# A change to a kernel

A Trainium2 kernel in Tile. Each change is traced through the code before it is run; then its result is given, and at the end why.

## The inputs

From the reference program:

~~~python
D_MODEL = 1024
BATCH = 1
SEQ = 1024
DEPTH = 1
MIX_WIDTH = D_MODEL
DA_HEADS = 4
DA_QK_DIM = 64
DA_V_DIM = 2 * DA_QK_DIM
DA_WIDTH = DA_HEADS * DA_V_DIM
RET_HEADS = 4
RET_QK_DIM = 64
RET_V_DIM = 2 * RET_QK_DIM
RET_WIDTH = RET_HEADS * RET_V_DIM
Q_BLOCK = 128
RET_CHUNK = 128
EPS = 1e-6
DA_Q_COLS = DA_HEADS * 2 * DA_QK_DIM
DA_K_COLS = DA_HEADS * 2 * DA_QK_DIM
DA_V_COLS = DA_WIDTH
DA_G_COLS = DA_WIDTH
RET_Q_COLS = RET_HEADS * RET_QK_DIM
RET_K_COLS = RET_HEADS * RET_QK_DIM
RET_V_COLS = RET_WIDTH
RET_G_COLS = RET_WIDTH
IN_WIDTH = DA_Q_COLS + DA_K_COLS + DA_V_COLS + DA_G_COLS + RET_Q_COLS + RET_K_COLS + RET_V_COLS + RET_G_COLS
kernel_name = "hymba_diffattn_retention_encoder"
_drawn_inputs = setup_inputs
def setup_inputs(seed: int = 0) -> dict:
    key = jax.random.key(seed)
    ks = jax.random.split(key, 14)
    x = jax.random.normal(ks[0], (BATCH, SEQ, D_MODEL), jnp.float32)
    norm_w = 1.0 + 0.02 * jax.random.normal(ks[1], (DEPTH, D_MODEL), jnp.float32)
    w_in = jax.random.normal(ks[2], (DEPTH, D_MODEL, IN_WIDTH), jnp.float32) * D_MODEL ** -0.5
    q_norm_w = 1.0 + 0.02 * jax.random.normal(ks[3], (DEPTH, DA_QK_DIM), jnp.float32)
    k_norm_w = 1.0 + 0.02 * jax.random.normal(ks[4], (DEPTH, DA_QK_DIM), jnp.float32)
    lambda_q1 = 0.1 * jax.random.normal(ks[5], (DEPTH, DA_QK_DIM), jnp.float32)
    lambda_k1 = 0.1 * jax.random.normal(ks[6], (DEPTH, DA_QK_DIM), jnp.float32)
    lambda_q2 = 0.1 * jax.random.normal(ks[7], (DEPTH, DA_QK_DIM), jnp.float32)
    lambda_k2 = 0.1 * jax.random.normal(ks[8], (DEPTH, DA_QK_DIM), jnp.float32)
    subln_w = 1.0 + 0.02 * jax.random.normal(ks[9], (DEPTH, DA_V_DIM), jnp.float32)
    gamma = 1.0 - 2.0 ** (-5.0 - jnp.arange(RET_HEADS, dtype=jnp.float32))
    base_logit = jnp.log(gamma) - jnp.log1p(-gamma)
    ret_decay_fwd = base_logit[None] + 0.1 * jax.random.normal(ks[10], (DEPTH, RET_HEADS), jnp.float32)
    ret_decay_bwd = base_logit[None] + 0.1 * jax.random.normal(ks[11], (DEPTH, RET_HEADS), jnp.float32)
    w_out = jax.random.normal(ks[12], (DEPTH, MIX_WIDTH, D_MODEL), jnp.float32) * (MIX_WIDTH ** -0.5) / math.sqrt(2.0 * DEPTH)
    return {"x": x, "norm_w": norm_w, "w_in": w_in, "q_norm_w": q_norm_w, "k_norm_w": k_norm_w,
            "lambda_q1": lambda_q1, "lambda_k1": lambda_k1, "lambda_q2": lambda_q2, "lambda_k2": lambda_k2,
            "subln_w": subln_w, "ret_decay_fwd": ret_decay_fwd, "ret_decay_bwd": ret_decay_bwd, "w_out": w_out}
def setup_inputs(seed=0):
    import zlib
    import numpy as np
    out = dict(_drawn_inputs(seed))
    spreads = {}
    factors = {'norm_w': 3.496,
     'q_norm_w': 8.0,
     'k_norm_w': 8.0,
     'lambda_q1': 8.0,
     'lambda_k1': 2.858,
     'lambda_q2': 4.231,
     'lambda_k2': 6.495,
     'subln_w': 8.0}
    for name, (base, spread) in spreads.items():
        noise = np.random.default_rng([zlib.crc32(name.encode()), seed]).standard_normal(out[name].shape)
        drawn = base * np.exp(spread * noise) if base else spread * noise
        out[name] = __import__('jax').numpy.asarray(drawn.astype(out[name].dtype))
    for name, factor in factors.items():
        out[name] = (out[name] * factor).astype(out[name].dtype)
    return out
~~~

## The kernel

This version passes the check below.

~~~python
from contextlib import ExitStack
import concourse.bass as bass
import concourse.tile as tile
from concourse import mybir
from concourse._compat import with_exitstack
F32 = mybir.dt.float32
F32R = mybir.dt.float32r
F16 = mybir.dt.float16
AF = mybir.ActivationFunctionType
ALU = mybir.AluOpType
AX = mybir.AxisListType
P = 128
S = 1024
D = 1024
NT = S // P
ND = D // P
H = 4
EPS = 1e-6
LAM_INIT = 0.2
SLOPES = [2.0 ** (-8.0 * (i + 1) / H) for i in range(H)]
DW = 1920
HI = 2500
HIW = 600
HIX = 900
HIG = 400
HIR = 700
HIK = 1500
OFF = 2500
PVD = 2
WARM = 16
BB = 36
WRAW = 6
RING = ("w0", "w0", "w0", "w0", "w1", "w1", "w1", "w1")
WB = {"w0": 4, "w1": 4}
LOOK = 2
EORDER = (4, 5, 6, 7, 0, 1, 2, 3)
FILL = (2, 1, 1, 2, 1, 1, 2, 1, 1, 2, 1, 1, 0, 0, 0, 0)
@with_exitstack
def kernel_body(
    ctx: ExitStack,
    tc: tile.TileContext,
    x: bass.AP,
    xT: bass.AP,
    w_a: bass.AP,
    w_r: bass.AP,
    w_g: bass.AP,
    w_o: bass.AP,
    vecs: bass.AP,
    lams: bass.AP,
    decay: bass.AP,
    dist: bass.AP,
    tab: bass.AP,
    out: bass.AP,
):
    nc = tc.nc
    PSUM = bass.MemoryType.PSUM
    DRAM = bass.MemoryType.DRAM
    V = nc.vector
    const = ctx.enter_context(tc.tile_pool(name="const", bufs=1))
    dram = ctx.enter_context(tc.tile_pool(name="dram", bufs=1, space=DRAM))
    psum = ctx.enter_context(tc.tile_pool(name="psum", bufs=1, space=PSUM))
    pool = ctx.enter_context(tc.tile_pool(name="pool", bufs=1))
    small = ctx.enter_context(tc.tile_pool(name="small", bufs=4))
    def ps_tile(tag, bufs):
        return psum.tile([P, 512], F32, tag=tag, name=tag, bufs=bufs)
    def ps_s():
        return psum.tile([P, 2, 512], F32, tag="s", name="s", bufs=2)
    def ps_t():
        return ps_tile("t", 2)
    def ps_p():
        return ps_tile("p", 1)
    def ps_o():
        return ps_tile("o", 1)
    def big(shape, dt=F32, name="b"):
        return pool.tile(shape, dt, tag="b", name=name, bufs=BB)
    vec_sb = const.tile([P, 16], F32, name="vec_sb")
    nc.sync.dma_start(out=vec_sb, in_=vecs)
    nw = vec_sb[:, 0:8]
    nnw = const.tile([P, 8], F32, name="nnw")
    V.tensor_scalar(out=nnw, in0=nw, scalar1=-1.0, scalar2=None, op0=ALU.mult)
    id_sb = const.tile([P, P + 2], F32, name="id_sb")
    ident = id_sb[:, 0:P]
    dist_sb = const.tile([P, DW], F16, name="dist_sb")
    dec_sb = const.tile([P, 8], F32, name="dec_sb")
    mhalf = const.tile([P, 16], F32, name="mhalf")
    nc.gpsimd.memset(mhalf, -0.5)
    rx = const.tile([P, NT], F32, name="rx")
    rx2 = const.tile([P, NT], F32, name="rx2")
    rx64 = const.tile([P, NT], F32, name="rx64")
    ssx = const.tile([P, NT], F32, name="ssx")
    wq = const.tile([P, H], F32, name="wq")
    sub8 = const.tile([P, 1], F32, name="sub8")
    nlam = const.tile([P, 1], F32, name="nlam")
    dmat = const.tile([P, H, P], F32, name="dmat")
    xi = const.tile([P, 2, 2, P], F32, name="xi")
    zk = const.tile([P, 2 * H], F32, name="zk")
    cdec = const.tile([P, 8], F32, name="cdec")
    rx_d = dram.tile([NT, P], F32, name="rx_d")
    f_d = [dram.tile([NT, P], F32, name=f"f_d{e}") for e in range(8)]
    o_d = [dram.tile([P, S], F32, name=f"o_d{e}") for e in range(8)]
    r_d = [[dram.tile([P, 4, 512], F32, name=f"r_d{p}{g}") for g in range(2)] for p in range(2)]
    g_d = [dram.tile([P, S], F32, name=f"g_d{e}") for e in range(8)]
    qkv_d = [[dram.tile([P, 4, 384], F32, name=f"qkv_d{h}{g}") for g in range(2)] for h in range(H)]
    pending = []
    def later(n, go):
        pending.append([n, go])
    def tick():
        for p in pending:
            p[0] -= 1
        while any(p[0] <= 0 for p in pending):
            k = next(i for i, p in enumerate(pending) if p[0] <= 0)
            pending.pop(k)[1]()
    def drain():
        while pending:
            tick()
    def run(gen):
        for _ in gen:
            pass
    X = {}
    xr = {}
    def load_x(kd, half):
        if kd not in xr:
            xr[kd] = big([P, S], name="xr")
        cs = slice(half * 512, (half + 1) * 512)
        nc.sync.dma_start(out=xr[kd][:, cs], in_=xT[kd * P:(kd + 1) * P, cs])
    def split_x(name, j, src, scale=None):
        t = big([P, 2, 512], F32R, name="x" + name)
        if scale is None:
            nc.scalar.copy(out=t[:, 0], in_=src)
            V.tensor_tensor(out=t[:, 1], in0=src, in1=t[:, 0].bitcast(F32), op=ALU.subtract)
        else:
            nc.scalar.activation(out=t[:, 0], in_=src, func=AF.Copy, scale=scale)
            V.scalar_tensor_tensor(out=t[:, 1], in0=src, scalar=scale, in1=t[:, 0].bitcast(F32), op0=ALU.mult,
                                   op1=ALU.subtract)
        X[name, j] = t
    lo, hi = slice(0, 512), slice(512, 1024)
    def make_x(name, j):
        k, m = j, 4 + j
        a, b = nw[:, k:k + 1], nw[:, m:m + 1]
        if name == "11":
            load_x(k, 0)
            split_x(name, j, xr[k][:, lo], a)
        elif name == "12":
            load_x(m, 0)
            split_x(name, j, xr[m][:, lo], b)
        elif name == "s3":
            load_x(k, 1)
            V.tensor_tensor(out=xr[k][:, lo], in0=xr[k][:, lo], in1=xr[k][:, hi], op=ALU.subtract)
            split_x(name, j, xr[k][:, lo], a)
        elif name == "s2":
            load_x(m, 1)
            nc.scalar.activation(out=xr[m][:, hi], in_=xr[m][:, hi], func=AF.Copy, scale=b)
            V.scalar_tensor_tensor(out=xr[k][:, hi], in0=xr[k][:, hi], scalar=a, in1=xr[m][:, hi], op0=ALU.mult,
                                   op1=ALU.add)
            V.scalar_tensor_tensor(out=xr[k][:, lo], in0=xr[k][:, lo], scalar=nnw[:, k:k + 1], in1=xr[m][:, hi],
                                   op0=ALU.mult, op1=ALU.add)
            split_x(name, j, xr[k][:, lo])
            V.scalar_tensor_tensor(out=xr[m][:, lo], in0=xr[m][:, lo], scalar=b, in1=xr[k][:, lo], op0=ALU.mult,
                                   op1=ALU.subtract)
        elif name == "s1":
            split_x(name, j, xr[k][:, hi])
        elif name == "22":
            split_x(name, j, xr[m][:, hi])
        elif name == "s4":
            split_x(name, j, xr[m][:, lo])
    slot = [0]
    def split_w(src, n):
        tag = RING[slot[0] % len(RING)]
        slot[0] += 1
        hl = pool.tile([P, 2, 512], F32R, tag=tag, name="whl", bufs=WB[tag])[:, :, :n]
        nc.scalar.copy(out=hl[:, 0], in_=src)
        nc.gpsimd.tensor_tensor(out=hl[:, 1], in0=src, in1=hl[:, 0].bitcast(F32), op=ALU.subtract)
        return hl
    def raw_w(src, n):
        r = pool.tile([P, 512], F32, tag="wraw", name="wraw", bufs=WRAW)[:, :n]
        nc.sync.dma_start(out=r, in_=src)
        return r
    def q_tile(shape, dt=F32, name="q"):
        return pool.tile(shape, dt, tag="q", name=name, bufs=4)
    FACTORS = (("11", "11"), ("12", "21"), ("s3", "t3"), ("s2", "t2"), ("s1", "t1"), ("22", "t4"), ("s4", "22"))
    FIRST, NEXT, LAST = (0, 1, 2, 3, 6, 4, 5), (0, 2, 1, 3, 6, 4, 5), (2, 3, 4, 5, 6, 0, 1)
    Q = {"11": 0, "12": 1, "21": 2, "22": 3}
    C11, C12, C21, C22 = (0, 0), (0, 1), (1, 0), (1, 1)
    EARLY = {0: ((C12, None),), 1: ((C11, C12),), 2: ((C21, C12),), 3: ((C12, C12), (C21, C21)),
             4: ((C22, C21), (C12, C12)), 5: ((C21, C21),), 6: ((C12, C12),)}
    LATE = {2: ((C21, None),), 3: ((C12, None), (C21, C21)), 4: ((C22, C21), (C12, C12)), 5: ((C21, C21),),
            6: ((C12, C12),), 0: ((C11, None), (C12, C12), (C22, C22), (C21, C21)), 1: ((C11, C11),)}
    DONE_EARLY = {1: (C11,), 4: (C22, C12), 5: (C21,)}
    DONE_LATE = {0: (C12, C22, C21), 1: (C11,)}
    def strassen(ws, n, bank, done, order):
        first, last = order is FIRST, order is LAST
        G = nc.gpsimd if first else V
        chain = {}
        C = {}
        def make_w(name, j):
            load = lambda q: raw_w(ws[Q[q], j], n)
            if name in Q:
                return split_w(load(name), n)
            if name == "t3":
                chain[j] = q_tile([P, 512], name="tc")[:, :n]
                a, b = load("22"), load("12")
                G.tensor_tensor(out=chain[j], in0=a, in1=b, op=ALU.subtract)
                return split_w(chain[j], n)
            if name == "t2":
                a = load("11")
                G.tensor_tensor(out=chain[j], in0=chain[j], in1=a, op=ALU.add)
                return split_w(chain[j], n)
            if name == "t4":
                a = load("21")
                G.tensor_tensor(out=chain[j], in0=a, in1=chain[j], op=ALU.subtract)
                return split_w(chain[j], n)
            a, b = load("12"), load("11")
            G.tensor_tensor(out=a, in0=a, in1=b, op=ALU.subtract)
            return split_w(a, n)
        def finish(i, tp, one, both):
            for q, base in (LATE if last else EARLY)[i]:
                if (q, tp) not in C:
                    C[q, tp] = big([P, 2, n], name="c")
                o = C[q, tp]
                parts = [(o, both[:, :, :n], base and C[base, tp])] if both is not None else [
                    (o[:, u], one[u][:, :n], base and C[base, tp][:, u]) for u in range(2)]
                for to, ps, frm in parts:
                    if frm is None:
                        nc.scalar.copy(out=to, in_=ps)
                    else:
                        V.tensor_tensor(out=to, in0=ps, in1=frm, op=ALU.add)
            for q in (DONE_LATE if last else DONE_EARLY).get(i, ()):
                done(*q, tp, C[q, tp])
        for at, i in enumerate(order):
            xn, wn = FACTORS[i]
            wt = []
            with tc.high_priority(HIX if first else HIW):
                for j in range(4):
                    if first:
                        make_x(xn, j)
                    wt.append(make_w(wn, j))
            xs = [X[xn, j] for j in range(4)]
            def mm(ps, j, t, part):
                ts = slice(t * P, (t + 1) * P)
                ps = ps[:, :n]
                if part == 0:
                    nc.tensor.matmul(ps, xs[j][:, 0, ts], wt[j][:, 0], start=(j == 0), stop=False)
                    nc.tensor.matmul(ps, xs[j][:, 1, ts], wt[j][:, 0], start=False, stop=False)
                else:
                    nc.tensor.matmul(ps, xs[j][:, 0, ts], wt[j][:, 1], start=False, stop=(j == 3))
            if first and at < 3:
                pss = [bank() for _ in range(2)]
                for j in range(4):
                    for t in range(4):
                        mm(pss[t // 2][0][t % 2], j, t, 0)
                        mm(pss[t // 2][0][t % 2], j, t, 1)
                with tc.high_priority(HI):
                    for tp in range(2):
                        finish(i, tp, *pss[tp])
            else:
                for tp in range(2):
                    one, both = bank()
                    for u in range(2):
                        for part in (0, 1):
                            for j in range(4):
                                mm(one[u], j, 2 * tp + u, part)
                    with tc.high_priority(HI):
                        finish(i, tp, one, both)
            tick()
    def load_consts():
        nc.sync.dma_start(out=id_sb, in_=tab[:, 0:P + 2])
        nc.sync.dma_start(out=dec_sb, in_=decay.partition_broadcast(P))
        nc.sync.dma_start(out=dist_sb, in_=dist)
    def token_rms():
        for t in range(NT):
            xt = big([P, S], name="xt")
            nc.sync.dma_start(out=xt, in_=x[t * P:(t + 1) * P, :])
            nc.scalar.activation(out=xt, in_=xt, func=AF.Square, accum_out=ssx[:, t:t + 1])
        G = nc.gpsimd
        G.tensor_scalar(out=rx, in0=ssx, scalar1=1.0 / D, scalar2=EPS, op0=ALU.mult, op1=ALU.add)
        G.tensor_tensor(out=rx, in0=rx, in1=mhalf[:, 0:NT], op=ALU.pow)
        G.tensor_tensor(out=rx2, in0=rx, in1=rx, op=ALU.mult)
        G.tensor_scalar(out=rx64, in0=rx2, scalar1=1.0 / 64, scalar2=None, op0=ALU.mult)
    def small_setup():
        tab_sb = big([P, 4 * P + 2], name="tab_sb")
        nc.sync.dma_start(out=tab_sb, in_=tab[:, P + 2:5 * P + 4])
        t_up, t_dn, t_n1, t_nr = (tab_sb[:, i * P:(i + 1) * P] for i in range(4))
        t_zf, t_zb = tab_sb[:, 4 * P:4 * P + 1], tab_sb[:, 4 * P + 1:4 * P + 2]
        lam_sb = big([P, 256], name="lam_sb")
        nc.sync.dma_start(out=lam_sb, in_=lams.partition_broadcast(P))
        l3 = small.tile([P, 2], F32, name="l3", bufs=1)
        lj = pool.tile([P, 2, 64], F32, tag="osb", name="lj", bufs=3)
        lv = lam_sb.rearrange("p (a b c) -> p a b c", a=2, b=2)
        nc.vector.tensor_tensor(out=lj, in0=lv[:, :, 0, :], in1=lv[:, :, 1, :], op=ALU.mult)
        nc.vector.tensor_reduce(out=l3, in_=lj, axis=AX.X, op=ALU.add)
        le = small.tile([P, 2], F32, name="le", bufs=1)
        nc.scalar.activation(out=le, in_=l3, func=AF.Exp)
        nc.gpsimd.tensor_tensor(out=nlam, in0=le[:, 1:2], in1=le[:, 0:1], op=ALU.subtract)
        nc.gpsimd.tensor_scalar(out=nlam, in0=nlam, scalar1=-LAM_INIT, scalar2=None, op0=ALU.add)
        wqk = small.tile([P, 1], F32, name="wqk", bufs=1)
        nc.gpsimd.tensor_tensor(out=wqk, in0=vec_sb[:, 8:9], in1=vec_sb[:, 9:10], op=ALU.mult)
        for h in range(H):
            nc.gpsimd.tensor_scalar(out=wq[:, h:h + 1], in0=wqk, scalar1=0.125 / SLOPES[h], scalar2=None,
                                    op0=ALU.mult)
        nc.gpsimd.tensor_scalar(out=sub8, in0=vec_sb[:, 10:11], scalar1=1.0 - LAM_INIT, scalar2=None, op0=ALU.mult)
        sm = lambda n: small.tile([P, 8], F32, name=n, bufs=1)
        ng, mn, y, z, z2, ac, lg = sm("ng"), sm("mn"), sm("y"), sm("z"), sm("z2"), sm("ac"), sm("lg")
        V.tensor_scalar(out=ng, in0=dec_sb, scalar1=-1.0, scalar2=None, op0=ALU.mult)
        V.tensor_tensor(out=ng, in0=ng, in1=dec_sb, op=ALU.min)
        nc.scalar.activation(out=y, in_=ng, func=AF.Exp)
        V.tensor_scalar(out=mn, in0=dec_sb, scalar1=0.0, scalar2=None, op0=ALU.min)
        V.tensor_scalar(out=z, in0=y, scalar1=2.0, scalar2=None, op0=ALU.add)
        V.reciprocal(out=z, in_=z)
        V.tensor_tensor(out=z, in0=z, in1=y, op=ALU.mult)
        V.tensor_tensor(out=z2, in0=z, in1=z, op=ALU.mult)
        NS = 9
        V.tensor_scalar(out=ac, in0=z2, scalar1=-2.0 / (2 * NS + 1), scalar2=-2.0 / (2 * NS - 1), op0=ALU.mult,
                        op1=ALU.add)
        for k in range(NS - 2, -1, -1):
            V.tensor_tensor(out=ac, in0=ac, in1=z2, op=ALU.mult)
            V.tensor_scalar(out=ac, in0=ac, scalar1=-2.0 / (2 * k + 1), scalar2=None, op0=ALU.add)
        V.tensor_tensor(out=ac, in0=ac, in1=z, op=ALU.mult)
        V.tensor_tensor(out=lg, in0=mn, in1=ac, op=ALU.add)
        nc.scalar.activation(out=cdec, in_=lg, func=AF.Exp, scale=float(P))
        zz = small.tile([P, 8], F32, name="zz", bufs=1)
        V.tensor_scalar(out=zz[:, 0:4], in0=lg[:, 0:4], scalar1=t_zf, scalar2=None, op0=ALU.mult)
        V.tensor_scalar(out=zz[:, 4:8], in0=lg[:, 4:8], scalar1=t_zb, scalar2=None, op0=ALU.mult)
        nc.scalar.activation(out=zz, in_=zz, func=AF.Exp)
        V.tensor_scalar(out=zk, in0=zz, scalar1=0.125, scalar2=None, op0=ALU.mult)
        for h in range(H):
            V.tensor_scalar(out=dmat[:, h], in0=t_up, scalar1=lg[:, h:h + 1], scalar2=None, op0=ALU.mult)
            V.scalar_tensor_tensor(out=dmat[:, h], in0=t_dn, scalar=lg[:, 4 + h:5 + h], in1=dmat[:, h],
                                   op0=ALU.mult, op1=ALU.add)
            nc.scalar.activation(out=dmat[:, h], in_=dmat[:, h], func=AF.Exp)
        lgp = small.tile([P, 4], F32, name="lgp", bufs=1)
        for p in range(2):
            for d in range(2):
                for i in range(2):
                    hs = slice(i * 64, (i + 1) * 64)
                    V.tensor_copy(lgp[hs, 2 * p + d:2 * p + d + 1], lg[hs, 4 * d + 2 * p + i:4 * d + 2 * p + i + 1])
        for p in range(2):
            nc.scalar.activation(out=xi[:, p, 0], in_=t_n1, func=AF.Exp, scale=lgp[:, 2 * p:2 * p + 1])
            nc.scalar.activation(out=xi[:, p, 1], in_=t_nr, func=AF.Exp, scale=lgp[:, 2 * p + 1:2 * p + 2])
    def row_factor(f, dst):
        tp = ps_t()
        nc.tensor.transpose(tp[0:NT, 0:P], f, ident)
        fr = small.tile([NT, P], F32, name="fr", bufs=1)
        nc.vector.tensor_copy(fr, tp[0:NT, 0:P])
        nc.sync.dma_start(out=dst, in_=fr)
    def out_sums(ps, dst, ss):
        osb = pool.tile([P, 256], F32, tag="osb", name="osb", bufs=3)
        nc.scalar.copy(out=osb, in_=ps)
        nc.sync.dma_start(out=dst, in_=osb)
        def sums():
            sp = ps_t()
            for i in range(2):
                nc.tensor.transpose(sp[:, i * P:(i + 1) * P], osb[:, i * P:(i + 1) * P], ident)
            for i in range(2):
                nc.scalar.activation(out=sp[:, i * P:(i + 1) * P], in_=sp[:, i * P:(i + 1) * P], func=AF.Square,
                                     accum_out=ss[:, i:i + 1])
        later(1, sums)
    def out_factor(e, ss, s1=None):
        G = nc.gpsimd
        f = small.tile([P, NT], F32, name="f", bufs=2)
        if s1 is None:
            G.tensor_tensor(out=f, in0=ss, in1=rx2, op=ALU.mult)
            G.tensor_scalar(out=f, in0=f, scalar1=1.0 / P, scalar2=EPS, op0=ALU.mult, op1=ALU.add)
            G.tensor_tensor(out=f, in0=f, in1=mhalf[:, 0:NT], op=ALU.pow)
            G.tensor_tensor(out=f, in0=f, in1=rx, op=ALU.mult)
        else:
            e2 = small.tile([P, NT], F32, name="e2", bufs=2)
            G.tensor_tensor(out=e2, in0=s1, in1=s1, op=ALU.mult)
            G.tensor_scalar(out=e2, in0=e2, scalar1=EPS, scalar2=None, op0=ALU.mult)
            G.tensor_scalar(out=f, in0=ss, scalar1=1.0 / P, scalar2=None, op0=ALU.mult)
            G.tensor_tensor(out=f, in0=f, in1=e2, op=ALU.add)
            G.tensor_tensor(out=f, in0=f, in1=mhalf[:, 0:NT], op=ALU.pow)
        def rows():
            row_factor(f, f_d[e])
            factored.add(e)
        later(2, rows)
    def retention(pair):
        r = {}
        for g in range(2):
            for tp in range(2):
                t = big([P, 2, 512], name="r")
                nc.sync.dma_start(out=t, in_=r_d[pair][g][:, 2 * tp:2 * tp + 2, :])
                nc.gpsimd.tensor_tensor(
                    out=t[:, :, 256:512], in0=t[:, :, 256:512],
                    in1=rx2[:, 4 * g + 2 * tp:4 * g + 2 * tp + 2].unsqueeze(2).broadcast_to([P, 2, 256]), op=ALU.mult)
                r[g, tp] = t
        at = lambda t: r[t // 4, (t % 4) // 2][:, t % 2]
        qT = big([P, S], name="qT")
        kT = big([P, S], name="kT")
        qx = [big([P, S], name="qx") for _ in range(2)]
        for g in range(2):
            cs = slice(g * 512, (g + 1) * 512)
            tq = ps_t()
            tk = ps_t()
            for i in range(4):
                nc.tensor.transpose(tq[:, i * P:(i + 1) * P], at(4 * g + i)[:, 0:P], ident)
            for i in range(4):
                nc.tensor.transpose(tk[:, i * P:(i + 1) * P], at(4 * g + i)[:, P:2 * P], ident)
            nc.scalar.copy(out=qT[:, cs], in_=tq)
            nc.scalar.mul(out=kT[:, cs], in_=tk, mul=0.125)
            tq3 = tq.rearrange("p (a b) -> p a b", b=P)
            for i in range(2):
                hs = slice(i * 64, (i + 1) * 64)
                for d in range(2):
                    V.tensor_tensor(
                        out=qx[i][d * 64:(d + 1) * 64, cs].rearrange("p (a b) -> p a b", b=P), in0=tq3[hs],
                        in1=xi[hs, pair, d].unsqueeze(1).broadcast_to([64, 4, P]), op=ALU.mult)
        sts, kzs = [], []
        for i in range(2):
            h = 2 * pair + i
            vs = slice((2 + i) * P, (3 + i) * P)
            kz = big([P, NT, 2, 64], name="kz")
            for d in range(2):
                for c in range(4):
                    V.tensor_scalar(out=kz[:, 2 * c:2 * c + 2, d],
                                    in0=r[c // 2, c % 2][:, :, P + i * 64:P + (i + 1) * 64],
                                    scalar1=zk[:, h + 4 * d:h + 4 * d + 1], scalar2=None, op0=ALU.mult)
            st = big([P, NT, P], name="st")
            V.memset(st[0:64, 0], 0.0)
            V.memset(st[64:128, NT - 1], 0.0)
            us = ps_s()
            for g in range(2):
                u = us[:, g]
                for c in range(4):
                    t = 4 * g + c
                    nc.tensor.matmul(u[:, c * P:(c + 1) * P], kz[:, t].rearrange("p a b -> p (a b)"), at(t)[:, vs],
                                     start=True, stop=True)
            for c in range(NT - 1):
                cb = NT - 1 - c
                V.scalar_tensor_tensor(
                    out=st[0:64, c + 1], in0=st[0:64, c], scalar=cdec[0:64, h:h + 1],
                    in1=us[0:64, c // 4, (c % 4) * P:(c % 4 + 1) * P], op0=ALU.mult, op1=ALU.add)
                V.scalar_tensor_tensor(
                    out=st[64:128, cb - 1], in0=st[64:128, cb], scalar=cdec[64:128, 4 + h:5 + h],
                    in1=us[64:128, cb // 4, (cb % 4) * P:(cb % 4 + 1) * P], op0=ALU.mult, op1=ALU.add)
            sts.append(st)
        sss = [small.tile([P, NT], F32, name="ss", bufs=4) for _ in range(2)]
        for g in range(2):
            aa = ps_s()
            for c in range(4):
                t = 4 * g + c
                ts = slice(t * P, (t + 1) * P)
                for i in range(2):
                    hs = slice(i * 64, (i + 1) * 64)
                    nc.tensor.matmul(aa[:, i, c * P:(c + 1) * P], kT[hs, ts], qT[hs, ts], start=True, stop=True)
            for i in range(2):
                h = 2 * pair + i
                vs = slice((2 + i) * P, (3 + i) * P)
                ad = q_tile([P, 512], name="ad")
                V.tensor_tensor(out=ad.rearrange("p (a b) -> p a b", b=P),
                                in0=aa[:, i].rearrange("p (a b) -> p a b", b=P),
                                in1=dmat[:, h].unsqueeze(1).broadcast_to([P, 4, P]), op=ALU.mult)
                o = ps_o()
                for c in range(4):
                    t = 4 * g + c
                    os_ = o[:, c * P:(c + 1) * P]
                    nc.tensor.matmul(os_, at(t)[:, vs], ad[:, c * P:(c + 1) * P], start=True, stop=False)
                    nc.tensor.matmul(os_, sts[i][:, t], qx[i][:, t * P:(t + 1) * P], start=False, stop=True)
                for u in range(2):
                    out_sums(o[:, u * 256:(u + 1) * 256], o_d[4 + h][:, g * 512 + u * 256:g * 512 + (u + 1) * 256],
                             sss[i][:, 4 * g + 2 * u:4 * g + 2 * u + 2])
                tick()
        for i in range(2):
            h = 2 * pair + i
            later(2, lambda h=h, ss=sss[i]: out_factor(h + 4, ss))
    def att_load(h):
        qk = [big([P, 4, 256], name="qk") for _ in range(2)]
        vr = big([P, NT, P], name="vr")
        for g in range(2):
            nc.sync.dma_start(out=qk[g], in_=qkv_d[h][g][:, :, 0:256])
        for g in range(2):
            nc.sync.dma_start(out=vr[:, 4 * g:4 * g + 4], in_=qkv_d[h][g][:, :, 256:384])
        return dict(h=h, qk=qk, vr=vr, ws={}, q={}, sums=small.tile([P, 2, NT], F32, name="sums", bufs=2),
                    ss=small.tile([P, NT], F32, name="ssa", bufs=2))
    def att_norm(st):
        G = nc.gpsimd
        for g in range(2):
            qk = st["qk"][g]
            rs = slice(4 * g, 4 * g + 4)
            sq = big([P, 4, 256], name="sq")
            nc.scalar.activation(out=sq, in_=qk, func=AF.Square)
            f = small.tile([P, 4, 4], F32, name="f4", bufs=2)
            ff = f.rearrange("p a b -> p (a b)")
            V.tensor_reduce(out=ff, in_=sq.rearrange("p t (g d) -> p (t g) d", d=64), axis=AX.X, op=ALU.add)
            G.tensor_tensor(out=f, in0=f, in1=rx64[:, rs].unsqueeze(2).broadcast_to([P, 4, 4]), op=ALU.mult)
            G.tensor_scalar(out=ff, in0=ff, scalar1=EPS, scalar2=None, op0=ALU.add)
            G.tensor_tensor(out=ff, in0=ff, in1=mhalf, op=ALU.pow)
            G.tensor_tensor(out=f, in0=f, in1=rx[:, rs].unsqueeze(2).broadcast_to([P, 4, 4]), op=ALU.mult)
            qv = qk.rearrange("p t (g d) -> p (t g) d", d=64)
            G.tensor_tensor(out=qv, in0=qv, in1=ff.unsqueeze(2).broadcast_to([P, 16, 64]), op=ALU.mult)
        vr = st["vr"]
        st["v"] = [big([P, NT, P], F32R, name="av") for _ in range(2)]
        G.tensor_tensor(out=vr, in0=vr, in1=rx.unsqueeze(2).broadcast_to([P, NT, P]), op=ALU.mult)
        nc.scalar.copy(out=st["v"][0], in_=vr)
        G.tensor_tensor(out=st["v"][1], in0=vr, in1=st["v"][0].bitcast(F32), op=ALU.subtract)
    def att_keys(st):
        st["ks"] = [big([P, S], F32R, name="ks") for _ in range(2)]
        for g in range(2):
            cs = slice(g * 512, (g + 1) * 512)
            tk = ps_t()
            for i in range(4):
                nc.tensor.transpose(tk[:, i * P:(i + 1) * P], st["qk"][g][:, i, 128:256], ident)
            for m in range(2):
                hi_, lo_ = slice(m * 64, m * 64 + 64), slice(64 - m * 64, 128 - m * 64)
                nc.scalar.copy(out=st["ks"][m][hi_, cs], in_=tk[hi_])
                V.tensor_tensor(out=st["ks"][m][lo_, cs], in0=tk[hi_], in1=st["ks"][m][hi_, cs].bitcast(F32),
                                op=ALU.subtract)
    def att_queries(st, g):
        h = st["h"]
        tq = ps_t()
        for i in range(4):
            nc.tensor.transpose(tq[:, i * P:(i + 1) * P], st["qk"][g][:, i, 0:128], ident)
        qs, qw = (pool.tile([P, 2, 512], F32R, tag="w1", name=n, bufs=WB["w1"]) for n in ("qs", "qw"))
        for m in range(2):
            hi, lo = slice(m * 64, m * 64 + 64), slice(64 - m * 64, 128 - m * 64)
            nc.scalar.activation(out=qs[hi, m], in_=tq[hi], func=AF.Copy, scale=wq[hi, h:h + 1])
            V.scalar_tensor_tensor(out=qs[lo, m], in0=tq[hi], scalar=wq[hi, h:h + 1], in1=qs[hi, m].bitcast(F32),
                                   op0=ALU.mult, op1=ALU.subtract)
        nc.sync.dma_start(out=qw[0:64].bitcast(F32), in_=qs[64:128].bitcast(F32))
        nc.sync.dma_start(out=qw[64:128].bitcast(F32), in_=qs[0:64].bitcast(F32))
        st["q"][g] = qs, qw
    def att_scores(st, pr):
        h, sums = st["h"], st["sums"]
        qs, qw = st["q"][pr // 2]
        ws = []
        for i in range(2):
            t = 2 * pr + i
            qsl = slice((t % 4) * P, (t % 4 + 1) * P)
            pt = {}
            cf = small.tile([P, 1], F32, name="cf", bufs=8)
            for m in (1, 0):
                p = big([P, S], name="pt")
                mx = small.tile([P, 1], F32, name="mx", bufs=8)
                sp = ps_s()
                for c in range(2):
                    cs = slice(c * 512, (c + 1) * 512)
                    nc.tensor.matmul(sp[:, c], qs[:, m, qsl], st["ks"][m][:, cs], start=True, stop=False)
                    nc.tensor.matmul(sp[:, c], qw[:, m, qsl], st["ks"][m][:, cs], start=False, stop=True)
                d0 = 896 - 128 * t
                V.tensor_tensor_reduce(
                    out=p, in0=sp.rearrange("p a b -> p (a b)"), in1=dist_sb[:, d0:d0 + S], scale=-SLOPES[h],
                    scalar=3.0e38, op0=ALU.add, op1=ALU.min, accum_out=mx)
                nc.scalar.activation(out=p, in_=p, func=AF.Exp, scale=-1.0, bias=mx, accum_out=sums[:, m, t:t + 1])
                pt[m] = p
                if m == 1:
                    V.reciprocal(out=cf, in_=sums[:, 1, t:t + 1])
            V.tensor_scalar(out=cf, in0=cf, scalar1=sums[:, 0, t:t + 1], scalar2=nlam, op0=ALU.mult, op1=ALU.mult)
            if i == 0:
                V.scalar_tensor_tensor(out=pt[0], in0=pt[1], scalar=cf, in1=pt[0], op0=ALU.mult, op1=ALU.add)
            else:
                nc.scalar.activation(out=pt[1], in_=pt[1], func=AF.Copy, scale=cf)
                nc.gpsimd.tensor_tensor(out=pt[0], in0=pt[0], in1=pt[1], op=ALU.add)
            ws.append(pt[0])
        st["ws"][pr] = ws
    def att_values(st, pr):
        h, ws = st["h"], st["ws"][pr]
        o = ps_o()
        def transposed(kp):
            tw = ps_t()
            for kk in range(2):
                ks_ = slice((2 * kp + kk) * P, (2 * kp + kk + 1) * P)
                for i in range(2):
                    nc.tensor.transpose(tw[:, (2 * kk + i) * P:(2 * kk + i + 1) * P], ws[i][:, ks_], ident)
            wt = pool.tile([P, 2, 512], F32R, tag="w0", name="wt", bufs=WB["w0"])
            nc.scalar.copy(out=wt[:, 0], in_=tw)
            V.tensor_tensor(out=wt[:, 1], in0=tw, in1=wt[:, 0].bitcast(F32), op=ALU.subtract)
            return wt
        def product(kp, wt):
            for part in range(3):
                for kk in range(2):
                    kt = 2 * kp + kk
                    nc.tensor.matmul(o[:, 0:256], st["v"][part == 1][:, kt], wt[:, part == 2, kk * 256:(kk + 1) * 256],
                                     start=(kp == 0 and part == 0 and kk == 0), stop=(kp == 3 and part == 2 and kk == 1))
        wts = []
        for kp in range(4 + PVD):
            if kp < 4:
                wts.append(transposed(kp))
            if kp >= PVD:
                product(kp - PVD, wts[kp - PVD])
        out_sums(o[:, 0:256], o_d[h][:, pr * 256:(pr + 1) * 256], st["ss"][:, 2 * pr:2 * pr + 2])
    rxb = []
    gates = {}
    def load_half(c):
        for m in range(2):
            for j in range(4):
                if (f"{c + 1}{m + 1}", j) not in X:
                    k = 4 * m + j
                    r = pool.tile([P, 512], F32, tag="wraw", name="xc", bufs=WRAW)
                    nc.sync.dma_start(out=r, in_=xT[k * P:(k + 1) * P, c * 512:(c + 1) * 512])
                    split_x(f"{c + 1}{m + 1}", j, r, nw[:, k:k + 1])
    def gate(c, e):
        cs = slice(c * 512, (c + 1) * 512)
        wts = []
        with tc.high_priority(HIG):
            for kh in range(4):
                hl = pool.tile([P, 2, 2, P], F32R, tag="g", name="wg", bufs=5)
                r = pool.tile([P, 2, P], F32, tag="wraw", name="wgr", bufs=WRAW)
                nc.sync.dma_start(out=r, in_=w_g[e][:, 2 * kh:2 * kh + 2, :])
                nc.scalar.copy(out=hl[:, 0], in_=r)
                nc.gpsimd.tensor_tensor(out=hl[:, 1], in0=r, in1=hl[:, 0].bitcast(F32), op=ALU.subtract)
                wts.append(hl)
        gp = ps_p()
        for kd in range(ND):
            wt, j = wts[kd // 2], kd % 2
            xk = X[f"{c + 1}{kd // 4 + 1}", kd % 4]
            nc.tensor.matmul(gp, wt[:, 0, j], xk[:, 0], start=(kd == 0), stop=False)
            nc.tensor.matmul(gp, wt[:, 1, j], xk[:, 0], start=False, stop=False)
            nc.tensor.matmul(gp, wt[:, 0, j], xk[:, 1], start=False, stop=(kd == ND - 1))
        g = q_tile([P, 512], name="gate")
        with tc.high_priority(HI):
            V.tensor_tensor(out=g, in0=gp, in1=rxb[0], op=ALU.mult)
        nc.sync.dma_start(out=g_d[e][:, cs], in_=g)
    mt = {}
    factored = set()
    def mix(e):
        assert e in factored
        g = big([P, S], name="gm")
        nc.sync.dma_start(out=g, in_=g_d[e])
        nc.scalar.activation(out=g, in_=g, func=AF.Silu)
        m = big([P, S], name="m")
        nc.sync.dma_start(out=m, in_=o_d[e])
        bc = big([P, S], name="bc")
        nc.sync.dma_start(out=bc, in_=f_d[e].rearrange("a b -> (a b)").partition_broadcast(P))
        nc.gpsimd.tensor_tensor(out=m, in0=m, in1=g, op=ALU.mult)
        V.tensor_tensor(out=g, in0=m, in1=bc, op=ALU.mult)
        h_, l_ = (big([P, S], F32R, name="mt") for _ in range(2))
        if e < 4:
            nc.scalar.activation(out=h_, in_=g, func=AF.Copy, scale=sub8)
            V.scalar_tensor_tensor(out=l_, in0=g, scalar=sub8, in1=h_.bitcast(F32), op0=ALU.mult, op1=ALU.subtract)
        else:
            nc.scalar.copy(out=h_, in_=g)
            V.tensor_tensor(out=l_, in0=g, in1=h_.bitcast(F32), op=ALU.subtract)
        mt[e] = h_, l_
    warm = q_tile([P, 512], F16, name="warm")
    V.memset(warm, 0.0)
    wps = ps_o()
    for i in range(WARM):
        nc.tensor.matmul(wps, warm[:, 0:P], warm, start=True, stop=True)
    def pair_s():
        t = ps_s()
        return [t[:, 0], t[:, 1]], t
    turn = [0]
    def banks(kinds):
        def bank():
            turn[0] += 1
            return kinds[turn[0] % len(kinds)]()
        return bank
    all8 = (pair_s, pair_s, lambda: ([ps_t(), ps_t()], None), lambda: ([ps_p(), ps_o()], None))
    def spill(to):
        def done(g, c, tp, t):
            nc.sync.dma_start(out=to[c][g][:, 2 * tp:2 * tp + 2, :], in_=t)
        return done
    strassen(w_r, 512, banks(all8), spill(r_d), FIRST)
    load_consts()
    token_rms()
    small_setup()
    strassen(w_a[0], 384, banks(all8), spill(qkv_d[0:2]), NEXT)
    row_factor(rx, rx_d)
    strassen(w_a[1], 384, banks(all8[0:1] + all8[3:4]), spill(qkv_d[2:4]), LAST)
    for j in range(4):
        del X["22", j]
    with tc.high_priority(HIR):
        retention(0)
        st0 = att_load(0)
        att_norm(st0)
    retention(1)
    att_keys(st0)
    def fills():
        for c in range(2):
            load_half(c)
            rb = pool.tile([P, 512], F32, tag="rxb", name="rxb", bufs=1)
            nc.sync.dma_start(out=rb, in_=rx_d[4 * c:4 * c + 4].rearrange("a b -> (a b)").partition_broadcast(P))
            rxb[:] = [rb]
            for e in (4, 5, 6, 7, 0, 1, 2, 3):
                gate(c, e)
                yield
    fill = fills()
    sts = {0: st0}
    steps = [(h, pr) for h in range(H) for pr in range(4)]
    def ahead(n):
        for h_, p_ in steps[n:n + 1]:
            if p_ % 2 == 0:
                att_queries(sts[h_], p_ // 2)
            att_scores(sts[h_], p_)
    for n in range(LOOK):
        ahead(n)
    for n, (h, pr) in enumerate(steps):
        st = sts[h]
        with tc.high_priority(OFF):
            ahead(n + LOOK)
            att_values(st, pr)
        if h + 1 < H:
            if pr == 0:
                sts[h + 1] = att_load(h + 1)
                with tc.high_priority(HIK):
                    att_norm(sts[h + 1])
            if pr == 1:
                with tc.high_priority(HIK):
                    att_keys(sts[h + 1])
        if pr == 3:
            later(2, lambda st=st: out_factor(st["h"], st["ss"], st["sums"][:, 0]))
        for _ in range(FILL[n]):
            next(fill, None)
        tick()
        if h == 3:
            mix(4 + pr)
    drain()
    for e in range(4):
        mix(e)
    wos = {}
    def load_wo(c, e, tag):
        raw = pool.tile([P, 512], F32, tag="wraw", name="wor", bufs=WRAW)
        nc.sync.dma_start(out=raw, in_=w_o[c, e])
        wo = pool.tile([P, 2, 512], F32R, tag=tag, name="wo", bufs=BB if tag == "b" else WB[tag])
        nc.scalar.copy(out=wo[:, 0], in_=raw)
        nc.gpsimd.tensor_tensor(out=wo[:, 1], in0=raw, in1=wo[:, 0].bitcast(F32), op=ALU.subtract)
        wos[c, e] = wo
    with tc.high_priority(HIW):
        for i, e in enumerate(EORDER):
            load_wo(0, e, RING[4:][i] if i < 4 else "w0")
    def out_mm(ps, c, t, e):
        ts = slice(t * P, (t + 1) * P)
        nc.tensor.matmul(ps, mt[e][0][:, ts], wos[c, e][:, 0], start=(e == EORDER[0]), stop=False)
        nc.tensor.matmul(ps, mt[e][0][:, ts], wos[c, e][:, 1], start=False, stop=False)
        nc.tensor.matmul(ps, mt[e][1][:, ts], wos[c, e][:, 0], start=False, stop=(e == EORDER[-1]))
    def out_end(ps, c, t):
        ts, cs = slice(t * P, (t + 1) * P), slice(c * 512, (c + 1) * 512)
        xo = big([P, 512], name="xo")
        nc.sync.dma_start(out=xo, in_=x[ts, cs])
        V.tensor_tensor(out=xo, in0=ps, in1=xo, op=ALU.add)
        nc.sync.dma_start(out=out[ts, cs], in_=xo)
    s4 = [ps_s() for _ in range(2)]
    pss = [s[:, u] for s in s4 for u in range(2)] + [ps_t(), ps_t(), ps_p(), ps_o()]
    for e in EORDER:
        for t in range(NT):
            out_mm(pss[t], 0, t, e)
    for e in EORDER:
        load_wo(1, e, "b")
    for t in range(NT):
        out_end(pss[t], 0, t)
    for tp in range(NT // 2):
        ps = ps_s()
        for u in range(2):
            for e in EORDER:
                out_mm(ps[:, u], 1, 2 * tp + u, e)
            out_end(ps[:, u], 1, 2 * tp + u)
def kernel(**inputs):
    import numpy as np
    import concourse.bacc as _bacc
    import concourse.tile as _tile
    from concourse import mybir as _mybir
    from concourse.bass_utils import run_bass_kernel_spmd as _run
    f32 = np.float32
    a = {k: np.asarray(v) for k, v in inputs.items()}
    x = np.ascontiguousarray(a["x"][0])
    w = a["w_in"][0]
    def blocks(cols):
        return np.ascontiguousarray(w[:, cols].reshape(ND, P, len(cols)).transpose(1, 0, 2))
    def quarters(cols):
        n = len(cols) // 2
        return np.ascontiguousarray(w[:, cols].reshape(2, 4, P, 2, n).transpose(0, 3, 1, 2, 4)).reshape(4, 4, P, n)
    r = lambda s, n: list(range(s, s + n))
    head = lambda h: r(h * 128, 128) + r(512 + h * 128, 128) + r(1024 + h * 128, 128)
    w_a = np.stack([quarters(head(2 * u) + head(2 * u + 1)) for u in range(2)])
    w_r = quarters(sum((r(2048 + 128 * p, 128) + r(2304 + 128 * p, 128) + r(2560 + 256 * p, 256) for p in range(2)), []))
    w_g = np.stack([blocks(r((1536 if e < 4 else 3072) + 128 * (e % 4), 128)) for e in range(8)])
    w_o = np.ascontiguousarray(a["w_out"][0].reshape(8, P, 2, 512).transpose(2, 0, 1, 3))
    vecs = np.zeros((P, 16), f32)
    vecs[:, 0:8] = a["norm_w"][0].reshape(8, P).T
    vecs[:, 8] = np.concatenate([a["q_norm_w"][0]] * 2)
    vecs[:, 9] = np.concatenate([a["k_norm_w"][0]] * 2)
    vecs[:, 10] = a["subln_w"][0]
    lams = np.concatenate([a[n][0] for n in ("lambda_q1", "lambda_k1", "lambda_q2", "lambda_k2")])
    decay = np.concatenate([a["ret_decay_fwd"][0], a["ret_decay_bwd"][0]])
    i = np.arange(P)
    dist = -np.abs(i[:, None] - np.arange(DW)[None, :] + 896).astype(np.float16)
    n = np.arange(P, dtype=f32)
    tab = np.zeros((P, 5 * P + 4), f32)
    tab[:, 0:P] = np.eye(P)
    tab[:, P:P + 2] = 1.0
    tt = tab[:, P + 2:]
    tt[:, 0:P] = np.maximum(n[None, :] - n[:, None], 0)
    tt[:, P:2 * P] = np.maximum(n[:, None] - n[None, :], 0)
    tt[:, 2 * P:3 * P] = n[None, :] + 1
    tt[:, 3 * P:4 * P] = P - n[None, :]
    tt[:, 4 * P] = P - 1 - n
    tt[:, 4 * P + 1] = n
    arrays = {"x": x, "xT": np.ascontiguousarray(x.T), "w_a": w_a, "w_r": w_r, "w_g": w_g, "w_o": w_o,
              "vecs": vecs, "lams": lams, "decay": decay, "dist": dist, "tab": tab}
    arrays = {f"in_{k}_dram": v for k, v in arrays.items()}
    nc = _bacc.Bacc("TRN2", target_bir_lowering=False, num_devices=1, dynamic_dma_scratch_size=2048)
    args = [nc.dram_tensor(k, v.shape, _mybir.dt.from_np(v.dtype), kind="ExternalInput").ap()
            for k, v in arrays.items()]
    args.append(nc.dram_tensor("out_0_dram", (S, D), _mybir.dt.float32, kind="ExternalOutput").ap())
    with _tile.TileContext(nc) as tc:
        kernel_body(tc, *args)
    res = _run(nc, [arrays], core_ids=[0])
    return res.results[0]["out_0_dram"].reshape(1, S, D)
~~~

## The check

Each version is built for the chip and then run in the instruction-level simulator with its race detector on. The run must end, and the outputs must be finite and agree with the reference within bounds. A version can fail by a data race, a semaphore race, a deadlock, NaN or inf, wrong values, a read of memory that it has not written, or a refusal by the build. The simulator fills memory that was never written with NaN and refuses most reads of bytes that still belong to an earlier tile. Tile gives a tile its slot at its first write; tiles of one tag take their slots in the order in which the code first writes them, while other ready work may be reordered; a deadlock over slots is found when the kernel is built.

## Change 1, to the kernel above

~~~diff
--- before.py
+++ after.py
@@ -28,7 +28,9 @@
 OFF = 2500
 PVD = 2
 WARM = 16
-BB = 36
+BB = 28
+CB = 8
+GB = 4
 WRAW = 6
 RING = ("w0", "w0", "w0", "w0", "w1", "w1", "w1", "w1")
 WB = {"w0": 4, "w1": 4}
@@ -71,6 +73,8 @@
         return ps_tile("p", 1)
     def ps_o():
         return ps_tile("o", 1)
+    def small_slot(shape, dt=F32, name="c"):
+        return pool.tile(shape, dt, tag="c", name=name, bufs=CB)
     def big(shape, dt=F32, name="b"):
         return pool.tile(shape, dt, tag="b", name=name, bufs=BB)
     vec_sb = const.tile([P, 16], F32, name="vec_sb")
@@ -215,7 +219,7 @@
         def finish(i, tp, one, both):
             for q, base in (LATE if last else EARLY)[i]:
                 if (q, tp) not in C:
-                    C[q, tp] = big([P, 2, n], name="c")
+                    C[q, tp] = small_slot([P, 2, n])
                 o = C[q, tp]
                 parts = [(o, both[:, :, :n], base and C[base, tp])] if both is not None else [
                     (o[:, u], one[u][:, :n], base and C[base, tp][:, u]) for u in range(2)]
@@ -284,7 +288,7 @@
         lam_sb = big([P, 256], name="lam_sb")
         nc.sync.dma_start(out=lam_sb, in_=lams.partition_broadcast(P))
         l3 = small.tile([P, 2], F32, name="l3", bufs=1)
-        lj = pool.tile([P, 2, 64], F32, tag="osb", name="lj", bufs=3)
+        lj = pool.tile([P, 2, 64], F32, tag="osb", name="lj", bufs=2)
         lv = lam_sb.rearrange("p (a b c) -> p a b c", a=2, b=2)
         nc.vector.tensor_tensor(out=lj, in0=lv[:, :, 0, :], in1=lv[:, :, 1, :], op=ALU.mult)
         nc.vector.tensor_reduce(out=l3, in_=lj, axis=AX.X, op=ALU.add)
@@ -343,7 +347,7 @@
         nc.vector.tensor_copy(fr, tp[0:NT, 0:P])
         nc.sync.dma_start(out=dst, in_=fr)
     def out_sums(ps, dst, ss):
-        osb = pool.tile([P, 256], F32, tag="osb", name="osb", bufs=3)
+        osb = pool.tile([P, 256], F32, tag="osb", name="osb", bufs=2)
         nc.scalar.copy(out=osb, in_=ps)
         nc.sync.dma_start(out=dst, in_=osb)
         def sums():
@@ -417,37 +421,38 @@
             st = big([P, NT, P], name="st")
             V.memset(st[0:64, 0], 0.0)
             V.memset(st[64:128, NT - 1], 0.0)
-            us = ps_s()
+            us = []
             for g in range(2):
-                u = us[:, g]
+                u = ps_t()
                 for c in range(4):
                     t = 4 * g + c
                     nc.tensor.matmul(u[:, c * P:(c + 1) * P], kz[:, t].rearrange("p a b -> p (a b)"), at(t)[:, vs],
                                      start=True, stop=True)
+                us.append(u)
             for c in range(NT - 1):
                 cb = NT - 1 - c
                 V.scalar_tensor_tensor(
                     out=st[0:64, c + 1], in0=st[0:64, c], scalar=cdec[0:64, h:h + 1],
-                    in1=us[0:64, c // 4, (c % 4) * P:(c % 4 + 1) * P], op0=ALU.mult, op1=ALU.add)
+                    in1=us[c // 4][0:64, (c % 4) * P:(c % 4 + 1) * P], op0=ALU.mult, op1=ALU.add)
                 V.scalar_tensor_tensor(
                     out=st[64:128, cb - 1], in0=st[64:128, cb], scalar=cdec[64:128, 4 + h:5 + h],
-                    in1=us[64:128, cb // 4, (cb % 4) * P:(cb % 4 + 1) * P], op0=ALU.mult, op1=ALU.add)
+                    in1=us[cb // 4][64:128, (cb % 4) * P:(cb % 4 + 1) * P], op0=ALU.mult, op1=ALU.add)
             sts.append(st)
         sss = [small.tile([P, NT], F32, name="ss", bufs=4) for _ in range(2)]
         for g in range(2):
-            aa = ps_s()
+            aa = [ps_t() for _ in range(2)]
             for c in range(4):
                 t = 4 * g + c
                 ts = slice(t * P, (t + 1) * P)
                 for i in range(2):
                     hs = slice(i * 64, (i + 1) * 64)
-                    nc.tensor.matmul(aa[:, i, c * P:(c + 1) * P], kT[hs, ts], qT[hs, ts], start=True, stop=True)
+                    nc.tensor.matmul(aa[i][:, c * P:(c + 1) * P], kT[hs, ts], qT[hs, ts], start=True, stop=True)
             for i in range(2):
                 h = 2 * pair + i
                 vs = slice((2 + i) * P, (3 + i) * P)
                 ad = q_tile([P, 512], name="ad")
                 V.tensor_tensor(out=ad.rearrange("p (a b) -> p a b", b=P),
-                                in0=aa[:, i].rearrange("p (a b) -> p a b", b=P),
+                                in0=aa[i].rearrange("p (a b) -> p a b", b=P),
                                 in1=dmat[:, h].unsqueeze(1).broadcast_to([P, 4, P]), op=ALU.mult)
                 o = ps_o()
                 for c in range(4):
@@ -528,7 +533,7 @@
             pt = {}
             cf = small.tile([P, 1], F32, name="cf", bufs=8)
             for m in (1, 0):
-                p = big([P, S], name="pt")
+                p = small_slot([P, S], name="pt")
                 mx = small.tile([P, 1], F32, name="mx", bufs=8)
                 sp = ps_s()
                 for c in range(2):
@@ -592,7 +597,7 @@
         wts = []
         with tc.high_priority(HIG):
             for kh in range(4):
-                hl = pool.tile([P, 2, 2, P], F32R, tag="g", name="wg", bufs=5)
+                hl = pool.tile([P, 2, 2, P], F32R, tag="g", name="wg", bufs=GB)
                 r = pool.tile([P, 2, P], F32, tag="wraw", name="wgr", bufs=WRAW)
                 nc.sync.dma_start(out=r, in_=w_g[e][:, 2 * kh:2 * kh + 2, :])
                 nc.scalar.copy(out=hl[:, 0], in_=r)
@@ -605,7 +610,7 @@
             nc.tensor.matmul(gp, wt[:, 0, j], xk[:, 0], start=(kd == 0), stop=False)
             nc.tensor.matmul(gp, wt[:, 1, j], xk[:, 0], start=False, stop=False)
             nc.tensor.matmul(gp, wt[:, 0, j], xk[:, 1], start=False, stop=(kd == ND - 1))
-        g = q_tile([P, 512], name="gate")
+        g = pool.tile([P, 512], F32, tag="go", name="gate", bufs=2)
         with tc.high_priority(HI):
             V.tensor_tensor(out=g, in0=gp, in1=rxb[0], op=ALU.mult)
         nc.sync.dma_start(out=g_d[e][:, cs], in_=g)
@@ -655,15 +660,16 @@
     small_setup()
     strassen(w_a[0], 384, banks(all8), spill(qkv_d[0:2]), NEXT)
     row_factor(rx, rx_d)
-    strassen(w_a[1], 384, banks(all8[0:1] + all8[3:4]), spill(qkv_d[2:4]), LAST)
+    strassen(w_a[1], 384, banks(all8[0:1]), spill(qkv_d[2:4]), LAST)
     for j in range(4):
         del X["22", j]
     with tc.high_priority(HIR):
         retention(0)
         st0 = att_load(0)
         att_norm(st0)
+        att_keys(st0)
+        att_queries(st0, 0)
     retention(1)
-    att_keys(st0)
     def fills():
         for c in range(2):
             load_half(c)
@@ -676,26 +682,26 @@
     fill = fills()
     sts = {0: st0}
     steps = [(h, pr) for h in range(H) for pr in range(4)]
-    def ahead(n):
+    def queries(n):
         for h_, p_ in steps[n:n + 1]:
-            if p_ % 2 == 0:
+            if p_ % 2 == 0 and n > 0:
                 att_queries(sts[h_], p_ // 2)
-            att_scores(sts[h_], p_)
     for n in range(LOOK):
-        ahead(n)
+        queries(n)
+        att_scores(sts[0], n)
     for n, (h, pr) in enumerate(steps):
         st = sts[h]
+        if h + 1 < H and pr == 0:
+            sts[h + 1] = att_load(h + 1)
+            with tc.high_priority(HIK):
+                att_norm(sts[h + 1])
         with tc.high_priority(OFF):
-            ahead(n + LOOK)
             att_values(st, pr)
-        if h + 1 < H:
-            if pr == 0:
-                sts[h + 1] = att_load(h + 1)
-                with tc.high_priority(HIK):
-                    att_norm(sts[h + 1])
-            if pr == 1:
-                with tc.high_priority(HIK):
-                    att_keys(sts[h + 1])
+            if h + 1 < H and pr == 2:
+                att_keys(sts[h + 1])
+            queries(n + LOOK)
+            for h_, p_ in steps[n + LOOK:n + LOOK + 1]:
+                att_scores(sts[h_], p_)
         if pr == 3:
             later(2, lambda st=st: out_factor(st["h"], st["ss"], st["sums"][:, 0]))
         for _ in range(FILL[n]):
@@ -787,7 +793,7 @@
     arrays = {"x": x, "xT": np.ascontiguousarray(x.T), "w_a": w_a, "w_r": w_r, "w_g": w_g, "w_o": w_o,
               "vecs": vecs, "lams": lams, "decay": decay, "dist": dist, "tab": tab}
     arrays = {f"in_{k}_dram": v for k, v in arrays.items()}
-    nc = _bacc.Bacc("TRN2", target_bir_lowering=False, num_devices=1, dynamic_dma_scratch_size=2048)
+    nc = _bacc.Bacc("TRN2", target_bir_lowering=False, num_devices=1, dynamic_dma_scratch_size=1024)
     args = [nc.dram_tensor(k, v.shape, _mybir.dt.from_np(v.dtype), kind="ExternalInput").ap()
             for k, v in arrays.items()]
     args.append(nc.dram_tensor("out_0_dram", (S, D), _mybir.dt.float32, kind="ExternalOutput").ap())
~~~

### Trace

1. Hunks in order.
   - `BB` goes from 36 to 28; `CB = 8` and `GB = 4` are new.
   - `small_slot` opens a new tag "c" with 8 slots. The Strassen accumulators `C[q, tp]` and the attention `pt` tiles move there from tag "b".
   - "osb" goes from 3 to 2 slots, in `small_setup` and `out_sums`.
   - In `retention`, `us` and `aa` move from one two-bank "s" tile to two "t" tiles each.
   - Tag "g" goes from 5 to 4 slots. The gate output leaves "q" for a new tag "go" with 2 slots.
   - The LAST Strassen uses `all8[0:1]` only.
   - `att_keys(st0)` and `att_queries(st0, 0)` move ahead of `retention(1)`.
   - The main loop runs `att_load` and `att_norm`, then `att_values`, then `att_keys` at `pr == 2`, then queries and scores.
   - `dynamic_dma_scratch_size` halves to 1024.

2. SBUF space, in bytes per partition, padded to 32.
   - Pool: b 28*4096 = 114688, c 8*4096 = 32768, q 8192, w0 16384, w1 16384, wraw 12288, osb 2048, g 8192, rxb 2048, go 4096. The sum is 217088.
   - Const: 64+32+544+3840+32+64+128+96+2048+2048+32+32 = 8960.
   - Small: the setup tiles l3, le, wqk, seven `sm`, zz and lgp come to 384. Then fr 512, f 64, e2 64, ss 128, sums 128, ssa 64, f4 128, cf 256, mx 256. The sum is 1984.
   - The total is 228032. The Trainium skill's SBUF page gives 224 KiB active per partition, with descriptor scratch taken from it: 229376 - 1024 = 228352. It fits, with at most 320 to spare. No DMA here is issued from gpsimd, so no printed DMA needs the smaller scratch.

3. Tag "c" in the Strassens. With `EARLY` in FIRST order, the first writes are C12 (tp 0, 1) at i=0, C11 at i=1, C21 at i=2 and C22 at i=4. That is 8 tiles for 8 slots. The next call's C12 waits only for FIRST's spill DMAs, which need nothing from the next call. No cycle here.

4. Tag "c" in attention. `att_scores` writes four `pt` tiles and keeps two. After scores 0, 2 stay live; during scores 1, up to 6. In the loop `att_values(st, 0)` precedes scores 2, so at most 2 remain from step 1, plus 4 new ones. A middle trip is the same, and at n=14 and n=15 the slice `steps[n + LOOK:...]` is empty. 8 slots suffice.

5. Tag "b" in FIRST: do 28 slots hold what is live? The order `(0, 1, 2, 3, 6, 4, 5)` gives names 11, 12, s3, s2, s4, s1, 22. Every `split_x` writes `t = big([P, 2, 512], F32R, ...)`, and `load_x` writes `xr[kd] = big([P, S], ...)` once per kd. Nothing earlier uses tag "b". Running the loop:
   - "11", j=0..3: xr[0..3] and X["11", 0..3], 8 tiles.
   - "12": xr[4..7] and X["12", ·], 16.
   - "s3": `load_x(k, 1)` fills the other half of an existing xr, plus 4 X tiles, 20.
   - "s2": 4 more X tiles, 24.
   - "s4": 4 more X tiles, 28.
   - "s1", j=0: `split_x(name, j, xr[k][:, hi])` asks for tile 29.

6. Can any of the 28 be released before that write?
   - xr[0..3]: the last accessor is this very "s1" split, reading `xr[k][:, hi]`. Its first instruction, `nc.scalar.copy(out=t[:, 0], in_=src)`, is the first write of the new tile and needs the slot. The release of xr[0] therefore waits for the instruction that waits for a slot.
   - xr[4..7]: last read by "22" through `split_x(name, j, xr[m][:, hi])`. That split writes X["22", j], which comes after X["s1", ·] in the same tag, so it cannot take a slot first.
   - X["11"], X["12"], X["s3"], X["s2"], X["s4"], 20 tiles: `make_x` runs only under `if first`. NEXT and LAST take `xs = [X[xn, j] for j in range(4)]` again, and "11" and "12" are read by `gate` besides.

7. Could later matmuls run early and free X["s3"], X["s2"] or X["s4"]? Their last readers are in LAST. Its PSUM tiles of tag "s" are first written after FIRST's. FIRST still has "s1" and "22" to multiply, and both its i=4 and i=5 take banks in turn, "s" among them. Those matmuls need X["s1", ·] and X["22", ·], and the weight tiles of w0 and w1 are ordered in the same way. So LAST cannot run past the blocked factor, and no tile of the 28 is freed.

8. Did the larger count hold before? At "s1", j=0 the old tag held the same 28 plus C12 and C21 in two halves each, 32, with C11 already spilled. The new tile was 33 of 36, and xr[0] was freed after it. Moving the accumulators to "c" took 8 slots away while at most 4 of them were in use at this point. The 28 X and xr tiles themselves did not shrink, so 29 are needed against 28.

9. Even past this point, X alone comes to 7 names times 4 = 28 tiles, live until LAST. `token_rms` then asks for `xt = big([P, S], name="xt")`, and `row_factor(rx, rx_d)` depends on it. That is a second shortage in the same tag.

10. `retention` on tag "t". `aa[0]` and `aa[1]` fill both banks. `ad` for i=0 frees one, and the `sums` called from `tick()` take it. `aa[1]` is freed by the i=1 `ad`, a VectorE read that needs no later "t" tile. Each bank is its own tile, so bank sharing adds nothing. Closed.

11. Moved attention calls. `att_queries(st0, 0)` reads `wq`, written in `small_setup`, and `qk`, scaled in `att_norm`. `queries(0)` is skipped by `n > 0`, so `st["q"][0]` is set once. At n=2 `att_keys(sts[1])` comes before `att_scores(sts[1], 0)`, and `sts[1]` was loaded at n=0. In w1, the four slots hold g=0 and g=1 pairs, and the g=0 pair is released by scores 1, issued earlier. "go" and "g" are rings whose holders do not depend on later tiles; one gate uses exactly four `wg` tiles. These places close.

12. Weighing: the shortage of step 5 is met on every schedule, because the order of first writes within tag "b" is fixed and no release is reachable without tile 29. It is met in the first Strassen, ahead of everything else, while slots are assigned at the build. The forecast is a deadlock over the slots of tag "b" at X["s1", 0].

Verdict before the run: it deadlocks (chance of passing: 3 in 100).

### Result

The version deadlocked.

~~~text
DeadlockException: Deadlock detected!
Tile xs1_650 (needed by I-651, InstTensorCopy from kernel.py::133) is waiting for a slot of tag 'b' of pool 'pool' (bufs=28); all of that tag's slots are held by x11_147, x11_157, x11_167, x11_177, x12_243, x12_253, x12_263, x12_273, xr_145, xr_155, xr_165, xr_175, xr_241, xr_251, xr_261, xr_271, xs2_455, xs2_469, xs2_483, xs2_497, xs3_341, xs3_355, xs3_369, xs3_383, xs4_564, xs4_572, xs4_580, xs4_588.
Tile whl_966 (needed by I-967, InstTensorCopy from kernel.py::175) is waiting for a slot of tag 'w1' of pool 'pool' (bufs=4); all of that tag's slots are held by whl_658, whl_669, whl_680, whl_691.
Tile whl_1046 (needed by I-1047, InstTensorCopy from kernel.py::175) is waiting for a slot of tag 'w0' of pool 'pool' (bufs=4); all of that tag's slots are held by whl_763, whl_772, whl_781, whl_790.
Tile wraw_1142 (needed by I-1143, InstDMACopy from kernel.py::180) is waiting for a slot of tag 'wraw' (without tag= or offset=, a tile's tag is its name) of pool 'pool' (bufs=6); all of that tag's slots are held by wraw_1132, wraw_1137, wraw_964, wraw_969, wraw_974, wraw_979.
If the tiles on a line above must be live at the same time, raise bufs= for their tag or give some of them another tag.
  line 800, in kernel: with _tile.TileContext(nc) as tc:
~~~

## Trying a fix

Steps 5 and 6 found it: xs1_650 is tile 29, and the 28 holders named for tag 'b' are the eight xr tiles and twenty X tiles counted there. A repair can supply one more slot within the space; "c" can yield it, as seven accumulators suffice.

~~~diff
--- before.py
+++ after.py
@@ -29,6 +29,6 @@
 PVD = 2
 WARM = 16
-BB = 28
-CB = 8
+BB = 29
+CB = 7
 GB = 4
 WRAW = 6
~~~

Each "s1" or "22" split frees an xr slot for the next. After FIRST, 28 X tiles leave one slot, which xt, tab_sb and lam_sb take in turn. Tag "c" peaks at seven in LAST: C11 of tp 1 waits for spills of tp 0, which do not need it; the scores need five. Space stays 228032. The risk is the single spare slot of "b" before LAST, or a shortage the first stop hid; both look unlikely. Chance of passing: 84 in 100.

The patched version passed the check.

The patched version passed, which bears out the cause and shows that 29 slots in "b" and 7 in "c" build and run under the check; it was not run on a chip. The patch cures the fault at equal bytes and keeps the split. It gives up one accumulator slot, so in LAST `C11` of tp 1 has to wait for a slot that a spill frees. Counted in code order, with each tile freed at its last use, the peaks are seven and five; no smaller `CB` was run, so seven is not shown to be the least that works.

## Why change 1 failed

The deciding rule, given by the check's text, is that a tile takes its slot at its first write and that tiles of one tag are first written in code order. So no later tile of "b" can take a slot ahead of tile 29. Other ready work may be reordered, but by step 7 the products that would free a slot wait, through the PSUM and weight tags, behind the blocked factor. Before the change, accumulators and splits drew on the same 36 slots, and those that the accumulators left unused could serve the splits.

On a chip. The build stops while the instructions are being ordered, so no program exists and nothing reaches a chip.

The trace in hindsight. The forecast was right. Steps 5 and 6 decided it, and the message's "w1" and "w0" lines fit step 7.

Step 9's "second shortage" is real as a count of 28 live `X` tiles, but a deadlock from it was not shown: LAST takes only `all8[0:1]` and keeps its accumulators in "c", so it could perhaps free splits without `xt`. The patched version has a 29th slot for `xt` and does not meet it. Step 2's space sum recounts to 228032, and the patch leaves it unchanged; the pass shows that this total fits, though not that step 2's limit is exact. The pass also agrees with steps 10 and 11.

To carry over. When a shared slot tag is split into two, recount the tiles live in each part at every first write, in code order, and check whether some holder can be released without the instruction that asks for the slot, or anything that waits for it.
